# A change to a kernel

A Trainium2 kernel in raw Bass. Each change is traced through the code before it is run; then its result is given, and at the end why.

## The inputs

From the reference program:

~~~python
D_MODEL = 1024
BATCH = 1
SEQ = 512
DEPTH = 1
HGRN_KDIM = 128
HGRN_VDIM = 128
HGRN_HEADS = D_MODEL // HGRN_KDIM
HGRN_WIDTH = HGRN_HEADS * HGRN_KDIM
GLA_CHUNK = 64
SG_CHUNK = 128
SG_GROUP_CH = 128
SG_GROUPS = D_MODEL // SG_GROUP_CH
SG_WIDTH = SG_GROUPS * SG_GROUP_CH
IN_SPLITS = (HGRN_WIDTH, HGRN_WIDTH, HGRN_WIDTH, HGRN_WIDTH, HGRN_WIDTH,
             SG_WIDTH, SG_WIDTH, SG_WIDTH, D_MODEL, D_MODEL)
IN_WIDTH = 5 * HGRN_WIDTH + 3 * SG_WIDTH + 2 * D_MODEL
RMS_EPS = 1e-6
LN_EPS = 1e-5
LB_FLOOR = 1e-20
CHUNK = 64
MIX_WIDTH = D_MODEL
POOL_WIDTH = MIX_WIDTH // 2
POOL_WINDOWS = (2, 4, 8, 16)
POOL_GROUP = POOL_WIDTH // len(POOL_WINDOWS)
ATTN_HEADS = 8
HEAD_DIM = (MIX_WIDTH - POOL_WIDTH) // ATTN_HEADS
ATTN_WIDTH = ATTN_HEADS * HEAD_DIM
IDX_HEADS = 8
IDX_DIM = 64
TOPK_MAX = 256
Q_BLOCK = 128
ROPE_THETA = 10000.0
MEM_TOKENS = 256
MEM_HEADS = 4
MEM_HEAD_DIM = 128
MEM_WIDTH = MEM_HEADS * MEM_HEAD_DIM
N_GROUPS = 4
EXPERTS_PER_GROUP = 8
def setup_inputs(seed=0):
    out = dict(first_inputs(seed))
    for name, value in second_inputs(seed + 1).items():
        if name != "x":
            out[name + "_2"] = value
    return out
def setup_inputs(seed=0):
    import zlib
    import numpy as np
    out = dict(_drawn_inputs(seed))
    spreads = {}
    factors = {'ln_b': 3.783,
     'q_norm_2': 5.612,
     'k_norm_2': 4.76,
     'idx_k_norm_2': 3.475,
     'xattn_norm_2': 5.247,
     'mem_norm_2': 4.311,
     'xattn_q_norm_2': 5.267,
     'xattn_k_norm_2': 7.776,
     'router_group_b_2': 19.16,
     'router_expert_b_2': 35.247,
     'ffn_norm_2': 8.0}
    for name, (base, spread) in spreads.items():
        noise = np.random.default_rng([zlib.crc32(name.encode()), seed]).standard_normal(out[name].shape)
        drawn = base * np.exp(spread * noise) if base else spread * noise
        out[name] = __import__('jax').numpy.asarray(drawn.astype(out[name].dtype))
    for name, factor in factors.items():
        out[name] = (out[name] * factor).astype(out[name].dtype)
    return out
~~~

## The kernel

This version passes the check below. Parts that the changes do not touch are left out, as marked.

~~~python
import math
from contextlib import ExitStack
import numpy as np
import concourse.bass as bass
from concourse import mybir
ALU = mybir.AluOpType
ACT = mybir.ActivationFunctionType
AX_X = mybir.AxisListType.X
F32 = mybir.dt.float32
I32 = mybir.dt.int32
P = 128
T = 512
D = 1024
KT = D // P
# ... lines 15 to 26 left out
FF = 256
EXPERTS = 32
EPG = 8
CAP = 64
PAIRS = EXPERTS // 2
SLOT_ROUNDS = T // CAP
MORE = (SLOT_ROUNDS - 1) * EXPERTS
# ... lines 34 to 46 left out
NCOLS = sum(COLS_N.values())
QKV = 5
RING = 3
FILLS = [("v", n) for n in range(4)] + [("u", 0), ("u", 1)] + [("v", n) for n in range(4, 8)] \
    + [("u", n) for n in range(2, 8)] + [("g", n) for n in range(8)]
OPENING = 3
PER_HEAD = 2
CLOSING = len(FILLS) - OPENING - PER_HEAD * (HEADS - 1)
def mixer_units():
    units = [("p", j) for j in range(QKV)] + FILLS[:OPENING]
# ... lines 57 to 67 left out
def slot_value(unit):
    kind, n = unit
# ... lines 70 to 73 left out
    slot, before = UG_SLOT[unit]
# ... lines 75 to 77 left out
PLACES = 11
PARTS = [("g", 0, 0), ("g", 0, 1)]
# ... lines 80 to 82 left out
PART_AT = {part: n for n, part in enumerate(PARTS)}
class Chain:
    def __init__(self, eng, sem):
        self.eng, self.sem, self.n = eng, sem, 0
# ... lines 87 to 90 left out
    def restart(self):
        self.eng.wait_ge(self.sem, self.n)
        self.eng.sem_clear(self.sem)
        self.n = 0
def flat(ap):
    return ap.rearrange("p a c -> p (a c)")
class Core:
    def __init__(self, nc, ctx, dram):
        self.nc, self.ctx, self.dram = nc, ctx, dram
        self.names = 0
        self.scope, self.held = ExitStack(), []
        self.W = ctx.enter_context(nc.sbuf_tensor("weight_slots", [P, SLOTS, KT * P], F32))
        self.w_in = [ctx.enter_context(nc.semaphore(f"weight_slot_{j}")) for j in range(SLOTS)]
        self.w_n = [0] * SLOTS
        self.place_in = [ctx.enter_context(nc.semaphore(f"place_in_{i}")) for i in range(PLACES)]
    def sem(self, name):
        self.names += 1
        handle = self.scope.enter_context(self.nc.semaphore(f"{name}_{self.names}"))
        self.held.append(handle)
        return handle
    def recycle(self):
        runs = []
        for n in sorted(h.num for h in self.held):
# ... lines 114 to 152 left out
    def as_gate_up(self, i):
        return self.place(i).rearrange("p s c -> p (s c)").rearrange("p (x k c) -> p x k c", x=2, c=2 * FF)
    def as_down(self, i):
        return self.place(i).rearrange("p s c -> p (s c)").rearrange("p (x f c) -> p x f c", x=2, c=D)
    def load_gate_up(self, sp, i, pair, h):
        src = self.dram["w_gu"][bass.ds(pair, 1), :, h, :].rearrange("x p c -> p (x c)").rearrange("p (s c) -> p s c", c=KT * P)
        sp.dma_start(self.place(i), src).then_inc(self.place_in[i], 16)
# ... lines 160 to 169 stand in the diff
        for c in range(4):
            self.load_part(sp, c)
    def wide(self, j, n, c):
        return self.W[:, j:j + n, :].rearrange("p s c -> p (s c)").rearrange("p (k c) -> p k c", c=c)
def load_constants(core, ctx):
    nc = core.nc
    core.ones = ctx.enter_context(nc.sbuf_tensor("ones", [P, P], F32))
    core.ident = ctx.enter_context(nc.sbuf_tensor("ident", [P, P], F32))
    core.cols = ctx.enter_context(nc.sbuf_tensor("cols", [P, NCOLS], F32))
    core.eps = ctx.enter_context(nc.sbuf_tensor("eps", [P, 3], F32))
    core.spare = ctx.enter_context(nc.sbuf_tensor("spare", [P, 4], F32))
    core.xT = ctx.enter_context(nc.sbuf_tensor("xT", [P, KT, T], F32))
    core.hT = ctx.enter_context(nc.sbuf_tensor("hT", [P, KT, T], F32))
def col(core, name, k=0):
    c = COLS[name] + k
    return core.cols[:, c:c + 1]
def opening_stage(core, lead, rs, ahead):
    nc, dram, xT, hT = core.nc, core.dram, core.xT, core.hT
    PIECES = 4
    with ExitStack() as ctx:
        sq = ctx.enter_context(nc.sbuf_tensor("op_sq", [P, 2, T], F32))
        acc = ctx.enter_context(nc.sbuf_tensor("op_acc", [P, T], F32))
        pp = ctx.enter_context(nc.psum_tensor("op_p", [P, 2, 512], F32))
# ... lines 193 to 197 left out
        with nc.Block() as block:
            @block.sync
            def _(sp):
                sp.dma_start(core.cols[:], dram["cols"][:]).then_inc(cols_in, 16)
# ... lines 202 to 220 left out
            def _(act):
# ... lines 222 to 231 left out
                nc.scalar.activation(rs, total[:], ACT.Ln, bias=core.eps[:, 0:1], scale=1.0 / D).then_inc(rs_ready, 1)
# ... lines 233 to 255 left out
def gla_stage(core, yaT, vg, uT, gT, raw, rs1):
    nc, dram, hT = core.nc, core.dram, core.hT
    F_, B_, Q_, G_, V_ = range(QKV)
    scale = float(P) ** -0.5
    with ExitStack() as ctx:
        def sb(name, shape, dt=F32):
            return ctx.enter_context(nc.sbuf_tensor("gla_" + name, shape, dt))
        def ps(name, shape):
            return ctx.enter_context(nc.psum_tensor("gla_" + name, shape, F32))
# ... lines 265 to 278 left out
        S = sb("states", [P, 6, P])
# ... lines 280 to 706 left out
    half, n = divmod(u, 8)
    return half, n // 2 % 2, 2 * (n // 4) + n % 2
def blend_load(core, sp, m):
    u, x = divmod(m, 2)
    half, kind, pair = blend_unit(u)
    slot = 4 + 2 * (u % BLEND_RING) + x
    sp.dma_start(core.W[:, slot, :], core.dram["w_merge"][2 * pair + x, :, kind + 2 * half, :]).then_inc(core.w_in[slot], 16)
def quarter(t, tokens, tile):
    return t[:, tile, 256 * tokens:256 * tokens + 256]
def blend_stage(core, yaT, vg, uT, gT, mT, xr, ahead=()):
    nc, dram, hT = core.nc, core.dram, core.hT
    H = KT // 2
    Q = T // 2
    with ExitStack() as ctx:
        def sb(name, shape):
            return ctx.enter_context(nc.sbuf_tensor("bl_" + name, shape, F32))
# ... lines 723 to 731 left out
        pX, pY, pZ = (ctx.enter_context(nc.psum_tensor("bl_p_" + n, [P, 2, 512], F32)) for n in "xyz")
# ... lines 733 to 746 left out
        def loaded(u):
# ... lines 748 to 756 left out
        def source(u):
            half, kind, _ = blend_unit(u)
# ... lines 759 to 761 left out
        def formed(u):
            half, kind, _ = blend_unit(u)
            return (h_formed, 0) if kind == 0 else (y_formed, 4 * half)
        def target(u):
            half, kind, pair = blend_unit(u)
            return sig[:, pair % 2] if kind == 0 else mT[:, 2 * pair:2 * pair + 2] if half == 0 else val
        def number(u):
            half, kind, pair = blend_unit(u)
            return 4 * half + pair
        with nc.Block() as block:
# ... lines 772 to 786 left out
            def _(pe):
# ... lines 788 to 792 left out
                def x_first(u):
                    for j in slots(u):
                        pe.wait_ge(core.w_in[j], w0[j] + loaded(u))
# ... lines 796 to 861 left out
            def _(act):
                def first_out(u):
# ... lines 864 to 867 left out
                def both_out(u):
                    half, kind, pair = blend_unit(u)
# ... lines 870 to 903 left out
            def _(dve):
# ... lines 905 to 907 left out
                def sum_second(u):
                    for j in slots(u):
                        dve.wait_ge(core.w_in[j], w0[j] + loaded(u))
# ... lines 911 to 919 left out
                def form_12(src, own, sem, base):
                    sub(src[:, 0:H, Q:T], src[:, 0:H, Q:T], src[:, H:KT, Q:T]).then_inc(sem, 1)
                    dve.wait_ge(sem, base + 1)
                    sub(own[:, 0], src[:, 0:H, 0:Q], src[:, 0:H, Q:T]).then_inc(sem, 1)
                def form_3(src, own, sem, base):
                    dve.wait_ge(sem, base + 2)
                    sub(own[:, 1], src[:, H:KT, Q:T], own[:, 0]).then_inc(sem, 1)
                def form_4(src, own, sem):
                    sub(own[:, 2], src[:, H:KT, 0:Q], own[:, 0]).then_inc(sem, 1)
# ... lines 929 to 944 left out
                def gated(u):
                    half, kind, pair = blend_unit(u)
# ... lines 947 to 989 left out
                for u in range(BLEND_UNITS):
# ... lines 991 to 1002 left out
                    if u == 1 or u == 9:
                        src, base = (yaT, 0) if u == 1 else (uT, 4)
# ... lines 1005 to 1022 left out
def residual_stage(core, name, kt, src, x_from=None):
    nc, dram = core.nc, core.dram
    w = dram[name]
    J = 4
    with nc.psum_tensor(name + "_p", [P, J, 512], F32) as pp, nc.Block() as block:
# ... lines 1028 to 1055 left out
def residual_norm_stage(core, name, src, weight, x_from=None, first=None, rs1=None, scale=None, mem=None, before=(),
                        ahead=(), lead=(), rs=None):
    nc, dram, xT = core.nc, core.dram, core.xT
    w = dram[name]
    J = 4
    with ExitStack() as ctx:
        def sb(n, shape):
            return ctx.enter_context(nc.sbuf_tensor(f"rn_{n}{core.names}", shape, F32))
        def ps(n, shape):
            return ctx.enter_context(nc.psum_tensor(f"rn_p_{n}{core.names}", shape, F32))
# ... lines 1066 to 1078 left out
        with nc.Block() as block:
# ... lines 1080 to 1121 left out
            def _(act):
                nc.scalar.preload_act_table_set(LN_EXP)
                def inverse(out, total, eps, ready):
                    nc.scalar.activation(out, total, ACT.Ln, bias=eps, scale=1.0 / D).then_inc(ready, 1)
# ... lines 1126 to 1200 left out
def mid_stage(core, bias, v2, y2, y2T, qkT, u, rs1, ahead=()):
    nc, dram, hT = core.nc, core.dram, core.hT
    IH = 8
    KI, QI, Q, K, V, U = 0, 1, 5, 9, 13, 17
    PAD = 16
    with ExitStack() as ctx:
        def sb(n, shape):
            return ctx.enter_context(nc.sbuf_tensor("mid_" + n, shape, F32))
        def ps(n, shape):
            return ctx.enter_context(nc.psum_tensor("mid_p_" + n, shape, F32))
# ... lines 1211 to 1228 left out
        filled = [0, 0, 16, 16, 16, *[16] * 8, *[32] * NB, 32, 32]
        units = [(b, h) for b in (3, 2, 1) for h in range(IH)]
# ... lines 1231 to 1233 left out
        with nc.Block() as block:
# ... lines 1235 to 1245 left out
            def _(pe):
                def project(n, k0=0, k1=KT):
                    if k0 == 0:
                        pe.wait_ge(core.w_in[slots[n]], w0[slots[n]] + filled[n])
# ... lines 1250 to 1446 left out
def cross_stage(core, q23, kT, v, oT, rs1, ahead=()):
# ... lines 1448 to 1450 left out
    with ExitStack() as ctx:
        def sb(n, shape):
            return ctx.enter_context(nc.sbuf_tensor("cr_" + n, shape, F32))
        def ps(n, shape):
            return ctx.enter_context(nc.psum_tensor("cr_p_" + n, shape, F32))
# ... lines 1456 to 1466 left out
        with nc.Block() as block:
# ... lines 1468 to 1472 left out
            def _(pe):
# ... lines 1474 to 1497 left out
                def turn(h):
                    pe.wait_ge(n_done, h + 1)
                    for c in range(MB):
                        if h:
                            pe.wait_ge(t_out, MB * (h - 1) + c + 1)
                        for b in range(NB):
                            last = nc.tensor.transpose(pT[:, c, b * P:(b + 1) * P], pr[:, h % 2, b, c * P:(c + 1) * P],
                                                       core.ident[:])
                        last.then_inc(t_done, 1)
# ... lines 1507 to 1535 left out
            def _(act):
                chain = Chain(act, ach)
                def square(h, src):
                    if h >= 2:
                        act.wait_ge(ss_done, h - 1)
                    nc.scalar.activation(sq[:, h % 2], src, ACT.Square).then_inc(sq_done, 1)
# ... lines 1542 to 1622 left out
def sparse_attention_stage(core, qkT, v, bias, yT, first, u, y2, memT, kmT, vm, ahead=()):
    nc, dram, hT = core.nc, core.dram, core.hT
    dh, scale = 64, 64 ** -0.5
    PAD = 16
    units = [(t, b) for t in range(4) for b in range(NB - 1, -1, -1)]
    RINGP, RINGT = 3, 2
    with ExitStack() as ctx:
        def sb(n, shape):
            return ctx.enter_context(nc.sbuf_tensor("sa_" + n, shape, F32))
# ... lines 1632 to 1651 left out
        with nc.Block() as block:
# ... lines 1653 to 1661 left out
            def _(pe):
# ... lines 1663 to 1672 left out
                def turn(i):
                    t, b = units[i]
                    pe.wait_ge(n_done, i + 1)
                    for hh in range(2):
                        x = 2 * i + hh
                        if x >= RINGT:
                            pe.wait_ge(t_out, x - RINGT + 1)
                        for c in range(b + 1):
                            last = nc.tensor.transpose(pT[:, x % RINGT, c * P:(c + 1) * P],
                                                       pr[:, i % RINGP, hh, c * P:(c + 1) * P], core.ident[:])
                        last.then_inc(t_done, 1)
# ... lines 1684 to 1836 left out
            def _(dve):
# ... lines 1838 to 1883 left out
                def others(i):
# ... lines 1885 to 1894 left out
                    elif i == 11:
                        mem_normed(1)
                    elif i == 13:
                        store(2, 0)
                        pool_out(2, 1)
                    elif i == 14:
# ... lines 1901 to 1906 left out
                for i in range(len(units)):
                    norm(i)
                    if i + 2 < len(units):
                        top(i + 2)
                    others(i)
                store(3, 1)
# ... lines 1913 to 1919 stand in the diff
        own, at = room[:, at:at + math.prod(shape)], at + math.prod(shape)
        if len(shape) == 2:
            return own.rearrange("p (a b) -> p a b", b=shape[1])
        if len(shape) == 3:
            return own.rearrange("p (a b c) -> p a b c", b=shape[1], c=shape[2])
        return own
    return take
class Lot:
    def __init__(self, core, ctx):
        nc = core.nc
        self.room = ctx.enter_context(nc.sbuf_tensor("moe_room", [P, KT * P + 6 * FF + 2 * D], F32))
        self.banks = ctx.enter_context(nc.psum_tensor("moe_banks", [P, 8, 512], F32))
        kept = ctx.enter_context(nc.sbuf_tensor("moe_kept", [P, 2 * NB + CAP + 8 * NB + NB + 2 * (P + 4) + 4 + 8], F32))
        take = carve(kept[:], 0)
        self.ids, self.iota, self.unit, self.slot = take(2 * NB), take(CAP), take(2 * NB), take(2 * NB)
        self.unit_off = take(2 * NB)
        self.rs, self.rs_gate, self.rs_slot, self.rs2, self.zeros = take(NB), take(2, NB), take(2, P + 4), take(2, 2), take(8)
        self.ixc = ctx.enter_context(nc.sbuf_tensor("ex_ix", [P, 7], I32))
        self.x_stored = core.sem("x_stored")
        self.y_out, self.y_free = [core.sem("y_stored"), core.sem("y_stored")], core.sem("y_free")
        self.most_ready = core.sem("most_ready")
        self.t_done, self.ta_out, self.tb_out, self.hid_done, self.hT_done, self.ya, self.yb = (
            core.sem(n) for n in ("rows_turned", "turned_a", "turned_b", "hidden", "hiddenT", "y_a", "y_b"))
# ... lines 1943 to 1946 left out
def routing_programs(core, lot, omT, x_rows, gate, most, ixg, hg, hg_in, out):
    nc, dram, xT = core.nc, core.dram, core.xT
# ... lines 1949 to 1952 left out
    wr, br, desc, before = take(KT, 36), take(36), take(32), take(P)
# ... lines 1954 to 1957 left out
    m, at, rank, rnd = take(8, NB), take(2 * NB), take(2 * NB), take(2 * NB)
    at_slot, unit_one, unit_id = take(2 * NB, CAP), take(2 * NB, EXPERTS), take(2 * NB, EXPERTS)
# ... lines 1960 to 1962 left out
    pp, pX, pz, pt, pR, pL = (lot.banks[:, 0:2], lot.banks[:, 2:4], lot.banks[:, 4], lot.banks[:, 5], lot.banks[:, 6],
# ... lines 1964 to 1973 left out
    expo, chosen, summed, ranked, spread, listed, spread_rs, listed_rs, ix_ready, hg_clear, dch = (core.sem(n) for n in (
# ... lines 1975 to 1977 left out
    def sync(sp):
# ... lines 1979 to 1985 left out
        sp.dma_start(iota, dram["moe_iota"][:, 0:CAP]).then_inc(aux, 16)
# ... lines 1987 to 1999 left out
    def tensor(pe):
# ... lines 2001 to 2032 left out
        nc.tensor.matmul(pR[:, 0:P], before, flat(A), start=True, stop=False)
        pe.wait_ge(summed, 1)
        nc.tensor.matmul(pR[:, 0:P], core.ones[:], flat(Ac[:, 0:NB]), start=False, stop=True)
        nc.tensor.matmul(pC, core.ones[:], Ac[:, NB], start=True, stop=True).then_inc(ranked, 1)
        pe.wait_ge(spread, 1)
# ... lines 2038 to 2051 stand in the diff
        nc.scalar.preload_act_table_set(LN_EXP)
        def squares(part, lo, hi):
            if part and lo % 256 == 0:
                act.wait_ge(sq_out, part)
            own = lo % 256
            for n in range(NB):
# ... lines 2058 to 2079 left out
        nc.scalar.activation(rs, s1, ACT.Ln, bias=core.eps[:, 0:1], scale=1.0 / D).then_inc(rs_ready, 1)
# ... lines 2081 to 2088 left out
    def gpsimd(pool):
        pool.wait_ge(h_stored, 48)
        pool.wait_ge(hg_clear, 1)
        pool.wait_ge(ix_ready, 1)
# ... lines 2093 to 2095 left out
    def vector(dve):
        chain = Chain(dve, dch)
# ... lines 2098 to 2120 left out
        nc.vector.tensor_copy(zT, pz[0:36, :]).then_inc(z_out, 1)
# ... lines 2122 to 2140 left out
        chain(nc.vector.scalar_tensor_tensor(out=em, in0=O[:, 0], scalar=-3.0e30, in1=em, op0=ALU.mult,
                                             op1=ALU.add))
# ... lines 2143 to 2154 left out
        chain(nc.vector.scalar_tensor_tensor(out=unit, in0=rnd, scalar=float(EXPERTS), in1=at, op0=ALU.mult,
                                             op1=ALU.add))
        chain(nc.vector.scalar_tensor_tensor(out=slot, in0=rnd, scalar=-float(CAP), in1=rank, op0=ALU.mult,
                                             op1=ALU.add))
# ... lines 2159 to 2169 left out
        nc.vector.tensor_scalar(ixg[:, 0:PAIRS], ixg[:, 0:PAIRS], 1, None, ALU.arith_shift_right).then_inc(ix_ready, 1)
# ... lines 2171 to 2177 left out
        chain(nc.vector.scalar_tensor_tensor(out=m[:, 4], in0=m[:, 5], scalar=1.0, in1=m[:, 3], op0=ALU.add,
                                             op1=ALU.mult))
# ... lines 2180 to 2183 left out
        four, other = (t.rearrange("p (c n) e -> p c n e", n=NB) for t in (unit_one, unit_id))
        nc.vector.tensor_tensor(other, four, rs_gate.unsqueeze(3).to_broadcast([P, 2, NB, EXPERTS]),
# ... lines 2186 to 2190 left out
        chain(nc.vector.tensor_copy(rs_slot[:, :, 0:PAIRS], pz[:, 0:2 * PAIRS].rearrange("p (k u) -> p k u", k=2)))
# ... lines 2192 to 2194 left out
def expert_programs(core, lot, most, ixg, hg, hg_in, out):
    nc, dram = core.nc, core.dram
    take = carve(lot.room, 0)
    hgT, sa, hid, hidT, ys = take(KT, P), take(2, FF), take(2, FF), take(2, FF), take(2, D)
    spread_at, more_at = carve(lot.room, KT * P), carve(lot.room, KT * P + 6 * FF)
    at_slot, slot_id, slot_rs, at_unit = (spread_at(2 * NB, CAP), spread_at(2 * NB, CAP), spread_at(2 * NB, CAP),
                                          more_at(2 * NB, MORE))
# ... lines 2202 to 2215 stand in the diff
        def first_round():
            for c in range(PLACES, len(PARTS)):
                kind, u, h = PARTS[c - PLACES]
                sp.wait_ge(d_done if kind == "d" else gu_done if h else gu_half, u + 1)
                core.load_part(sp, c)
        def load_pair(e, pair):
            for h in range(2):
                core.load_gate_up(sp, gu_at[e][h], pair, h)
            return pair
        def run(r):
            first, n = r * PAIRS, PAIRS
            sp.wait_ge(gu_done, first)
            sp.wait_ge(d_done, first)
            for e in range(2):
                load_pair(e, e)
                core.load_down(sp, dn_at[e], e)
            with sp.Fori(0, n // 2 - 1) as i:
                for e in range(2):
                    done = sp.snap(i * 2 + (first + e + 1))
                    sp.wait_ge(gu_done, done)
                    pair = load_pair(e, sp.snap(i * 2 + (2 + e)))
                    sp.wait_ge(d_done, done)
# ... lines 2238 to 2240 left out
        with sp.If(sp.value_load(most[0:1, 0:1], min_val=0, max_val=T) > CAP):
            with sp.Fori(1, SLOT_ROUNDS) as r:
                run(r)
            for e in range(2):
                sp.wait_ge(y_out[e], SLOT_ROUNDS * first_out)
        for e in range(2):
            sp.wait_ge(y_out[e], first_out)
    def gpsimd(pool):
        def column(src, u):
            return src[:, u:u + 1] if isinstance(u, int) else src[:, bass.ds(u, 1)]
        def gather(u, e):
            pool.wait_ge(t_done, u + 1)
            chain(nc.gpsimd.tensor_copy(ixc[:, e:e + 1], column(ixg, u)))
            nc.gpsimd.indirect_dma_start(
                out=hg[:, e, :], out_offset=None, in_=core.h_rows[:],
                in_offset=bass.IndirectOffsetOnAxis(ap=ixc[:, e:e + 1], axis=0),
                bounds_check=T - 1, oob_is_err=False).then_inc(hg_in[e], 16)
        def scatter(u, e):
            own = ixc[:, 2 + e:3 + e]
            chain(nc.gpsimd.tensor_copy(own, column(ixg, u)))
            pool.wait_ge(ya, u + 2)
            nc.gpsimd.tensor_tensor(ixc[:, 4:5], own, own, ALU.add)
            pool.wait_ge(yb, u + 2)
            nc.gpsimd.tensor_tensor(ixc[:, 5:6], own, own, ALU.add)
            nc.gpsimd.indirect_dma_start(
                out=out[:], out_offset=bass.IndirectOffsetOnAxis(ap=ixc[:, 2 + e:3 + e], axis=0),
                in_=ys[:, e, :], in_offset=None, bounds_check=T - 1, oob_is_err=False,
                compute_op=ALU.add).then_inc(y_out[e], 16)
        def y_is_out(e, value):
            pool.wait_ge(y_out[e], value)
            nc.gpsimd.tensor_tensor(ixc[:, 6:7], ixc[:, 2 + e:3 + e], ixc[:, 2 + e:3 + e], ALU.add).then_inc(y_free, 1)
        def step(u, stored, ahead):
            if ahead:
                gather(u + 3, 0)
            y_is_out(0, stored)
            if not ahead:
                pool.wait_ge(y_free, u + 2)
            scatter(u, 1)
            if ahead:
                gather(u + 4, 1)
            y_is_out(1, stored)
            if not ahead:
# ... lines 2283 to 2302 stand in the diff
            gather(first + 3, 1)
            y_is_out(1, h * 16)
            pool.wait_ge(y_free, first + 2)
            scatter(first, 0)
            chain.restart()
            with pool.Fori(0, n // 2 - 1) as i:
                step(pool.snap(i * 2 + (first + 1)), pool.snap(i * 16 + 16 * (h + 1)), True)
            u = first + n - 1
            gather(u + 3, 0)
            y_is_out(0, (h + n // 2) * 16)
            pool.wait_ge(y_free, u + 2)
            scatter(u, 1)
            chain.restart()
        chain = Chain(pool, ix_ready)
        first_round()
        pool.wait_ge(lot.most_ready, 1)
        with pool.If(pool.value_load(most[0:1, 0:1], min_val=0, max_val=T) > CAP):
            pool.wait_ge(more_ready, 1)
# ... lines 2321 to 2326 left out
            for e in range(2):
                pool.wait_ge(hg_in[e], 16 * (SLOT_ROUNDS * PAIRS // 2 + 2 - e))
    def tensor(pe):
        def turn(u, e, seq):
            pe.wait_ge(hg_in[e], seq)
            pe.wait_ge(ta_out, u + 1)
            pe.wait_ge(tb_out, u + 1)
            for k in range(KT):
                last = nc.tensor.transpose(pT[:, k // 4, (k % 4) * P:(k % 4 + 1) * P],
                                           hg[:, e, k * P:(k + 1) * P], core.ident[:])
            last.then_inc(t_done, 1)
        def gate_up(u, e, at, w):
# ... lines 2339 to 2341 left out
            for k in range(KT):
                if k % 4 == 0:
                    pe.wait_ge(place_in[at[k // 4]], w[k // 4])
                for x in range(2):
                    rows = slice(CAP * x, CAP * x + CAP)
                    last = nc.tensor.matmul(pG[rows, e, :], hgT[:, k, rows], core.as_gate_up(at[k // 4])[:, x, k % 4, :],
                                            start=(k == 0), stop=(k == KT - 1))
                if k == KT // 2 - 1:
                    last.then_inc(gu_half, 1)
            last.then_inc(gu_done, 1)
        def turn_hidden(u, e):
            pe.wait_ge(hid_done, u + 3)
            pe.wait_ge(hT_done, u + 1)
            for f in range(FF // P):
                last = nc.tensor.transpose(pH[:, f * P:(f + 1) * P], hid[:, e, f * P:(f + 1) * P],
# ... lines 2357 to 2374 stand in the diff
            at = [PART_AT["g", u, h] for h in range(2)]
# ... lines 2376 to 2390 stand in the diff
            for n, what in enumerate((slot_id, slot_rs, at_slot)):
# ... lines 2392 to 2398 stand in the diff
            first, n = r * PAIRS, PAIRS
            h = r * (PAIRS // 2)
            def filled(at, i):
                return i * 16 + (r * (16 * (PAIRS // 2)) + 16 * (fills[at] - PAIRS // 2 + 1))
# ... lines 2403 to 2409 stand in the diff
            with pe.Fori(0, n // 2 - 1) as i:
                u = pe.snap(i * 2 + (first + 1))
                w = pe.snap(i * 16 + 16 * (h + 1))
                gate_up_at(u, 1, i)
                turn(u + 1, 0, w + 16)
                down_at(u - 1, 0, i)
                turn_hidden(u, 1)
                gate_up_at(u + 1, 0, i + 1)
                turn(u + 2, 1, w + 16)
                down_at(u, 1, i)
                turn_hidden(u + 1, 0)
# ... lines 2421 to 2423 left out
            turn_hidden(u, 1)
            down_at(u, 1, n // 2 - 1)
            turn(u + 1, 0, w + 16)
        turn(0, 0, 16)
        first_round()
        pe.wait_ge(lot.most_ready, 1)
        with pe.If(pe.value_load(most[0:1, 0:1], min_val=0, max_val=T) > CAP):
            list_rounds()
            turn(PAIRS, 0, 16 * (PAIRS // 2 + 1))
            with pe.Fori(1, SLOT_ROUNDS) as r:
                run(r)
    def scalar(act):
        def silu(u, e):
            act.wait_ge(gu_done, u + 1)
# ... lines 2438 to 2444 stand in the diff
            first, n = r * PAIRS, PAIRS
            silu(first, 0)
            with act.Fori(0, n // 2 - 1) as i:
                u = act.snap(i * 2 + (first + 1))
                silu(u, 1)
                copy_y(u - 1, 0)
                silu(u + 1, 0)
                copy_y(u, 1)
            u = first + n - 1
            silu(u, 1)
# ... lines 2455 to 2458 left out
        with act.If(act.value_load(most[0:1, 0:1], min_val=0, max_val=T) > CAP):
            with act.Fori(1, SLOT_ROUNDS) as r:
                run(r)
    def vector(dve):
        chain = Chain(dve, dch)
        def copy_rows(u, e):
            dve.wait_ge(t_done, u + 3)
            if not (isinstance(u, int) and u == 0):
                dve.wait_ge(gu_done, u)
# ... lines 2468 to 2473 left out
        def hidden(u, e):
            dve.wait_ge(silu_done, u + 1)
            if not (isinstance(u, int) and u == 0):
                dve.wait_ge(th_done, u)
            nc.vector.scalar_tensor_tensor(out=hid[:, e], in0=pG[:, e, FF:2 * FF], scalar=rs2[:, e, 1:2], in1=sa[:, e],
                                           op0=ALU.mult, op1=ALU.mult).then_inc(hid_done, 1)
        def copy_hidden(u, e):
            dve.wait_ge(th_done, u + 1)
            nc.vector.tensor_copy(hidT[:, e], pH[:, 0:FF]).then_inc(hT_done, 1)
        def copy_y(u, e):
            dve.wait_ge(d_done, u + 1)
            dve.wait_ge(y_free, u + 1)
            nc.vector.tensor_copy(ys[:, e, 512:1024], pY[:, 1, :]).then_inc(yb, 1)
        def run(r):
            first, n = r * PAIRS, PAIRS
            hidden(first, 0)
            copy_rows(first + 1, 1)
            copy_hidden(first, 0)
            with dve.Fori(0, n // 2 - 1) as i:
                u = dve.snap(i * 2 + (first + 1))
                hidden(u, 1)
                copy_rows(u + 1, 0)
                copy_y(u - 1, 0)
                copy_hidden(u, 1)
                hidden(u + 1, 0)
                copy_rows(u + 2, 1)
                copy_y(u, 1)
# ... lines 2501 to 2508 stand in the diff
        def list_rounds():
            for e in range(2):
                dve.wait_ge(y_out[e], first_out)
            def equal(out, n, value):
                return nc.vector.tensor_tensor(out, lot.iota[:, 0:n].unsqueeze(1).to_broadcast([P, 2 * NB, n]),
                                               value.unsqueeze(2).to_broadcast([P, 2 * NB, n]), ALU.is_equal)
# ... lines 2515 to 2517 left out
            chain(equal(at_slot, CAP, lot.slot))
            nc.vector.tensor_tensor(slot_id, at_slot, lot.ids.unsqueeze(2).to_broadcast([P, 2 * NB, CAP]), ALU.mult)
            nc.vector.tensor_tensor(slot_rs.rearrange("p (c n) e -> p c n e", n=NB),
                                    at_slot.rearrange("p (c n) e -> p c n e", n=NB),
                                    lot.rs.unsqueeze(1).unsqueeze(3).to_broadcast([P, 2, NB, CAP]), ALU.mult).then_inc(more_spread, 1)
            dve.wait_ge(more_spread, 1)
            gated = at_slot.rearrange("p (c n) e -> p c n e", n=NB)
            nc.vector.tensor_tensor(gated, gated, lot.rs_gate.unsqueeze(3).to_broadcast([P, 2, NB, CAP]),
                                    ALU.mult).then_inc(more_spread, 1)
            dve.wait_ge(more_listed, 1)
            chain(nc.vector.tensor_scalar(ixg[:, PAIRS:P], pL[:, 0:MORE // 2], 2.0 * T, None, ALU.add))
            nc.vector.tensor_scalar(ixg[:, PAIRS:P], ixg[:, PAIRS:P], 1, None, ALU.arith_shift_right).then_inc(more_ready, 1)
# ... lines 2530 to 2566 left out
def build(nc, dram, out):
    with ExitStack() as ctx:
        core = Core(nc, ctx, dram)
        load_constants(core, ctx)
        rs1 = ctx.enter_context(nc.sbuf_tensor("rs_final", [P, T], F32))
        core.W3 = ctx.enter_context(nc.sbuf_tensor("weight_slots_3", [P, 4, KT * P], F32))
# ... lines 2573 to 2580 left out
        with ExitStack() as first:
# ... lines 2582 to 2587 left out
            with nc.sbuf_tensor("gla_raw", [P, QKV, T], F32) as raw:
# ... lines 2589 to 2594 left out
            residual_norm_stage(core, "w_out", mT, "mix", xr, "final", rs1[:],
                                mem=memT,
                                before=[core.first_tiles("w_q", range(4, 8)), core.first_tiles("w_k", range(8, 12))],
                                ahead=[core.first_tiles("w_ki", [0]), core.first_tiles("w_qi", [1, 2, 3])],
                                lead=[y2T[:, 3], y2T[:, 4]], rs=y2T[:, 2])
        core.recycle()
        with ExitStack() as mix:
            def sb(name, shape):
                return mix.enter_context(nc.sbuf_tensor(name, shape, F32))
# ... lines 2604 to 2614 left out
            residual_norm_stage(core, "w_out2", y2T, "xattn", rs1=rs1[:], scale="final",
                                ahead=[core.first_tiles("w_xq", range(4))], lead=[omT[:, 0], omT[:, 1]], rs=omT[:, 2])
        mixer.close()
        with ExitStack() as moe:
            def sb(name, shape, dt=F32):
                return moe.enter_context(nc.sbuf_tensor(name, shape, dt))
# ... lines 2621 to 2627 left out
            hg_in = [moe.enter_context(nc.semaphore(f"rows_in_{e}")) for e in range(2)]
# ... lines 2629 to 2639 left out
def layout(inputs):
    a = {k: np.asarray(v) for k, v in inputs.items()}
    arr = {"xT": _rows(np.ascontiguousarray(a["x"][0].T))}
# ... lines 2643 to 2648 left out
    arr["b_s"] = a["b_s"][0].reshape(1, -1)
    arr["ln_w"], arr["ln_b"] = a["ln_w"], a["ln_b"]
    wa, wb = _tiles(a["w_proj_a"][0]), _tiles(a["w_proj_b"][0])
    arr["w_merge"] = np.ascontiguousarray(np.stack([w[64:72], wa, w[72:80], wb], 1).transpose(0, 2, 1, 3))
    arr["w_out"] = _tiles(a["w_out"][0])
    w2 = a["w_in_2"][0]
    t2 = _tiles(w2[:, 0:2560])
    arr["w_pool_in"], arr["w_q"], arr["w_k"], arr["w_qi"] = t2[0:4], t2[4:8], t2[8:12], t2[16:20]
    arr["w_ki"] = _tiles(np.concatenate([w2[:, 2560:2632], np.zeros((D, P - 72), w2.dtype)], 1))
    arr["w_v2"] = _rows(w2[:, 1536:2048]).reshape(P, -1)
    arr["pool_w"] = np.ascontiguousarray(a["pool_w_2"][0].transpose(1, 0, 2))
    arr["w_out2"] = _tiles(a["w_out_2"][0])
    arr["memT"] = _rows(np.ascontiguousarray(a["mem_2"][0].T))
    arr["w_xq"] = _tiles(a["xattn_wq_2"][0])
    arr["w_xk"] = _tiles(a["xattn_wkv_2"][0][:, 0:512])
    arr["w_xv"] = _rows(a["xattn_wkv_2"][0][:, 512:1024]).reshape(P, -1)
    arr["w_router"] = _rows(np.concatenate([a["router_group_w_2"][0], a["router_expert_w_2"][0]], 1)).reshape(P, -1)
# ... lines 2666 to 2674 stand in the diff
        "gnorm": _vec(a["gnorm_w"]), "final": _vec(a["final_norm_w"]), "mix": _vec(a["mix_norm_2"]),
        "pool_scale": _vec(a["pool_scale_2"]), "q_norm": np.tile(a["q_norm_2"].reshape(-1, 1), (2, 1)),
        "k_norm": np.tile(a["k_norm_2"].reshape(-1, 1), (2, 1)),
        "idx_norm": np.tile(a["idx_k_norm_2"].reshape(-1, 1), (2, 1)), "xattn": _vec(a["xattn_norm_2"]),
        "mem": _vec(a["mem_norm_2"]), "xq_norm": _vec(a["xattn_q_norm_2"]), "xk_norm": _vec(a["xattn_k_norm_2"]),
        "ffn": _vec(a["ffn_norm_2"]),
    }
    arr["cols"] = np.ascontiguousarray(np.concatenate([parts[n] for n in COLS_N], 1))
    return arr
# ... lines 2684 to 2689 left out
        half = P >> (l + 1)
        masks[:, l] = ((s[:, None] // (2 * half)) == (s[None] // (2 * half))) & ((s[:, None] // half) != (s[None] // half))
    masks[:, LEVELS] = np.eye(P)
    half = 32
# ... lines 2694 to 2718 left out
def kernel(**inputs):
# ... lines 2720 to 2723 left out
    dram = {k[3:]: nc.dram_tensor(k, v.shape, mybir.dt.from_np(v.dtype), kind="ExternalInput").ap()
# ... lines 2725 to 2729 left out
~~~

## The check

Each version is built for the chip and then run in the instruction-level simulator with its race detector on. The run must end, and the outputs must be finite and agree with the reference within bounds. A version can fail by a data race, a semaphore race, a deadlock, NaN or inf, wrong values, a read of memory that it has not written, or a refusal by the build. The simulator fills memory that was never written with NaN and refuses most reads of bytes that still belong to an earlier tile. The race detector takes semaphore waits and drains, with what follows from them, as order. Queue order serves between TensorE's matmuls and transposes, except in the row-tile case below; on another engine it does not order a compute instruction's write after an earlier compute instruction's read, whatever the distance. It also counts as data races, when nothing orders them, two engines on one PSUM bank and 32-partition quadrant, reads included; two matmuls from different row tiles of one tiling mode into one bank and quadrant; and two Pool instructions in which different Q7 cores both read or both write the same 16 partitions, the cores being counted from each operand's start partition. A wait on an engine's compute instruction covers its earlier compute instructions. Most reads of SBUF or PSUM bytes last written under another tensor's name are refused, padding included.

## Change 1, to the kernel above

~~~diff
--- before.py
+++ after.py
@@ -160,10 +160,17 @@
     def load_down(self, sp, i, pair):
         src = self.dram["w_dn"][bass.ds(pair, 1)].rearrange("x p c -> p (x c)").rearrange("p (s c) -> p s c", c=KT * P)
         sp.dma_start(self.place(i), src).then_inc(self.place_in[i], 16)
+    def load_down_half(self, sp, i, pair, half):
+        src = self.dram["w_dn"][pair].rearrange("p (x f c) -> p x f c", x=2, c=D)
+        cols = slice(half * 512, half * 512 + 512)
+        sp.dma_start(self.as_down(i)[:, :, :, cols], src[:, :, :, cols]).then_inc(self.place_in[i], 16)
     def load_part(self, sp, c):
         kind, u, h = PARTS[c]
         if kind == "g":
             self.load_gate_up(sp, c % PLACES, u, h)
+        elif u == PAIRS - 1:
+            for half in range(2):
+                self.load_down_half(sp, c % PLACES, u, half)
         else:
             self.load_down(sp, c % PLACES, u)
     def first_parts(self, sp, free):
@@ -1913,7 +1920,9 @@
     for j in (4, *range(6, SLOTS)):
         core.w_n[j] += 16
 def of_pairs(units, x):
-    return units.rearrange("p (g x m) -> p x g m", x=2, m=EPG)[:, x]
+    return units.rearrange("p (r y x m) -> p x r m y", y=2, x=2, m=EPG)[:, x]
+def in_pairs(units):
+    return units.rearrange("p (r m y) -> p r m y", y=2, m=EPG)
 def carve(room, at):
     def take(*shape):
         nonlocal at
@@ -2038,14 +2047,14 @@
         for j in range(2 * NB):
             for x in range(2):
                 units = of_pairs(unit_id[:, j], x)
-                last = nc.tensor.matmul(pL[CAP * x:CAP * x + CAP, 0:PAIRS], at_slot[:, j], units, start=(j == 0),
+                last = nc.tensor.matmul(in_pairs(pL[CAP * x:CAP * x + CAP, 0:PAIRS]), at_slot[:, j], units, start=(j == 0),
                                         stop=(j == 2 * NB - 1))
         last.then_inc(listed, 1)
         pe.wait_ge(spread_rs, 2)
         for kind, table in enumerate((unit_one, unit_id)):
             for j in range(2 * NB):
                 for x in range(2):
-                    last = nc.tensor.matmul(pz[CAP * x:CAP * x + CAP, kind * PAIRS:(kind + 1) * PAIRS], at_slot[:, j],
+                    last = nc.tensor.matmul(in_pairs(pz[CAP * x:CAP * x + CAP, kind * PAIRS:(kind + 1) * PAIRS]), at_slot[:, j],
                                             of_pairs(table[:, j], x), start=(j == 0), stop=(j == 2 * NB - 1))
         last.then_inc(listed_rs, 1)
     def scalar(act):
@@ -2202,14 +2211,14 @@
     ixc, rs2 = lot.ixc, lot.rs2
     pG, pT, pH, pY, pL = lot.banks[:, 0:2], lot.banks[:, 2:4], lot.banks[:, 4], lot.banks[:, 5:7], lot.banks[:, 7]
     y_out, y_free = lot.y_out, lot.y_free
-    ix_ready, gu_half, gu_done, silu_done, th_done, d_done, more_spread, more_listed, more_ready = (
-        core.sem(n) for n in ("ix_ready", "gate_up_half", "gate_up", "silu", "hidden_turned", "down", "spread_rounds",
+    ix_ready, gu_half, gu_done, silu_done, th_done, d_half, d_done, more_spread, more_listed, more_ready = (
+        core.sem(n) for n in ("ix_ready", "gate_up_half", "gate_up", "silu", "hidden_turned", "down_half", "down", "spread_rounds",
                               "listed_rounds", "rounds_ready"))
     t_done, ta_out, tb_out, hid_done, hT_done, ya, yb = (
         lot.t_done, lot.ta_out, lot.tb_out, lot.hid_done, lot.hT_done, lot.ya, lot.yb)
     first_out = 16 * (PAIRS // 2)
     place_in = core.place_in
-    fills = [len(range(i, len(PARTS), PLACES)) for i in range(PLACES)]
+    fills = [len(range(i, len(PARTS), PLACES)) + (i == PART_AT["d", PAIRS - 1, 0] % PLACES) for i in range(PLACES)]
     gu_at, dn_at = ((0, 1), (2, 3)), (4, 5)
     dch, ach = core.sem("dve_chain"), core.sem("act_chain")
     def sync(sp):
@@ -2283,20 +2292,32 @@
                 pool.wait_ge(y_free, u + 3)
             scatter(u + 1, 0)
             chain.restart()
+        def step_first(u, stored, ahead):
+            if ahead:
+                gather(u + 3, 0)
+            y_is_out(0, stored)
+            if not ahead:
+                pool.wait_ge(y_free, u + 2)
+            scatter(u + 1, 0)
+            if ahead:
+                gather(u + 4, 1)
+            y_is_out(1, stored)
+            if not ahead:
+                pool.wait_ge(y_free, u + 3)
+            scatter(u + 2, 1)
+            chain.restart()
         def first_round():
             gather(1, 1)
             gather(2, 0)
             gather(3, 1)
             pool.wait_ge(lot.x_stored, 16)
             scatter(0, 0)
+            scatter(1, 1)
             chain.restart()
             with pool.Fori(0, PAIRS // 2 - 2) as i:
-                step(pool.snap(i * 2 + 1), pool.snap(i * 16 + 16), True)
-            step(PAIRS - 3, first_out - 16, False)
+                step_first(pool.snap(i * 2 + 1), pool.snap(i * 16 + 16), True)
+            step_first(PAIRS - 3, first_out - 16, False)
             y_is_out(0, first_out)
-            pool.wait_ge(y_free, PAIRS + 1)
-            scatter(PAIRS - 1, 1)
-            chain.restart()
         def run(r):
             first, n = r * PAIRS, PAIRS
             h = r * (n // 2)
@@ -2357,18 +2378,17 @@
                                            core.ident[:])
             last.then_inc(th_done, 1)
         def down(u, e, at, w):
-            pe.wait_ge(place_in[at], w)
             pe.wait_ge(hT_done, u + 2)
-            pe.wait_ge(ya, u + 1)
-            pe.wait_ge(yb, u + 1)
             for half in range(2):
+                pe.wait_ge(place_in[at], w[half])
+                pe.wait_ge((ya, yb)[half], u + 1)
                 for f in range(FF // P):
                     for x in range(2):
                         rows = slice(CAP * x, CAP * x + CAP)
                         last = nc.tensor.matmul(pY[rows, half, :], hidT[:, e, f * P + CAP * x:f * P + CAP * x + CAP],
                                                 core.as_down(at)[:, x, f, half * 512:half * 512 + 512], start=(f == 0),
                                                 stop=(f == FF // P - 1))
-            last.then_inc(d_done, 1)
+                last.then_inc((d_half, d_done)[half], 1)
         def filled_first(c):
             return 16 * (c // PLACES + 1)
         def gate_up_first(u):
@@ -2376,15 +2396,18 @@
             gate_up(u, u % 2, [c % PLACES for c in at], [filled_first(c) for c in at])
         def down_first(u):
             c = PART_AT["d", u, 0]
-            down(u, u % 2, c % PLACES, filled_first(c))
+            w = filled_first(c)
+            down(u, u % 2, c % PLACES, [w, w + 16 if u == PAIRS - 1 else w])
         def first_round():
-            for u in range(PAIRS):
+            for u in range(PAIRS - 1):
                 gate_up_first(u)
-                if u + 1 < PAIRS:
-                    turn(u + 1, (u + 1) % 2, 16 * ((u + 1) // 2 + 1))
+                turn(u + 1, (u + 1) % 2, 16 * ((u + 1) // 2 + 1))
                 if u:
                     down_first(u - 1)
                 turn_hidden(u, u % 2)
+            gate_up_first(PAIRS - 1)
+            turn_hidden(PAIRS - 1, (PAIRS - 1) % 2)
+            down_first(PAIRS - 2)
             down_first(PAIRS - 1)
         def list_rounds():
             pe.wait_ge(more_spread, 2)
@@ -2392,7 +2415,7 @@
                 for j in range(2 * NB):
                     for x in range(2):
                         units = of_pairs(at_unit[:, j], x)
-                        last = nc.tensor.matmul(pL[CAP * x:CAP * x + CAP, n * (MORE // 2):(n + 1) * (MORE // 2)], what[:, j],
+                        last = nc.tensor.matmul(in_pairs(pL[CAP * x:CAP * x + CAP, n * (MORE // 2):(n + 1) * (MORE // 2)]), what[:, j],
                                                 units, start=(j == 0), stop=(j == 2 * NB - 1))
             last.then_inc(more_listed, 1)
         def run(r):
@@ -2403,7 +2426,8 @@
             def gate_up_at(u, e, i):
                 gate_up(u, e, gu_at[e], [pe.snap(filled(at, i)) for at in gu_at[e]])
             def down_at(u, e, i):
-                down(u, e, dn_at[e], pe.snap(filled(dn_at[e], i)))
+                w = pe.snap(filled(dn_at[e], i))
+                down(u, e, dn_at[e], [w, w])
             gate_up_at(first, 0, 0)
             turn(first + 1, 1, 16 * (h + 1))
             turn_hidden(first, 0)
@@ -2438,7 +2462,7 @@
             act.wait_ge(hid_done, u + 1)
             nc.scalar.activation(sa[:, e], pG[:, e, 0:FF], ACT.Silu, scale=rs2[:, e, 0:1]).then_inc(silu_done, 1)
         def copy_y(u, e):
-            act.wait_ge(d_done, u + 1)
+            act.wait_ge(d_half, u + 1)
             act.wait_ge(y_free, u + 1)
             nc.scalar.copy(ys[:, e, 0:512], pY[:, 0, :]).then_inc(ya, 1)
         def run(r):
@@ -2501,8 +2525,8 @@
                 copy_hidden(u + 1, 0)
             u = first + n - 1
             hidden(u, 1)
+            copy_hidden(u, 1)
             copy_y(u - 1, 0)
-            copy_hidden(u, 1)
             copy_y(u, 1)
             if not isinstance(r, int):
                 copy_rows(u + 1, 0)
@@ -2666,9 +2690,9 @@
     arr["router_b"] = np.concatenate([a["router_group_b_2"], a["router_expert_b_2"]], 1)
     gw, uw, dw = (a[f"expert_w_{n}_2"][0] for n in ("gate", "up", "down"))
     gu = np.concatenate([gw.reshape(EXPERTS, KT, P, FF), uw.reshape(EXPERTS, KT, P, FF)], 3)
-    arr["w_gu"] = np.ascontiguousarray(gu.reshape(2, 2, EPG, 2, KT // 2, P, 2 * FF).transpose(0, 2, 5, 3, 1, 4, 6)).reshape(
+    arr["w_gu"] = np.ascontiguousarray(gu.reshape(2, 2, EPG, 2, KT // 2, P, 2 * FF).transpose(2, 0, 5, 3, 1, 4, 6)).reshape(
         PAIRS, P, 2, -1)
-    arr["w_dn"] = np.ascontiguousarray(dw.reshape(2, 2, EPG, FF // P, P, D).transpose(0, 2, 4, 1, 3, 5)).reshape(PAIRS, P, -1)
+    arr["w_dn"] = np.ascontiguousarray(dw.reshape(2, 2, EPG, FF // P, P, D).transpose(2, 0, 4, 1, 3, 5)).reshape(PAIRS, P, -1)
     arr["w_xo"] = _tiles(a["xattn_wo_2"][0])
     parts = {
         "norm_w": _vec(a["norm_w"]), "lb": np.concatenate([_vec(a["lower_bounds"][0, 0]), _vec(a["lower_bounds"][0, 1])], 1),
~~~

### Trace

1. Hunks in order.
 - `load_down_half` and `load_part`: the `d` part of pair 15 becomes two DMAs, 16 each on one `place_in`.
 - `of_pairs`/`in_pairs`: pair numbering changes; outputs in pL and pz are viewed r, m, y.
 - Semaphores: `d_half` is added, and `fills` gains 1 for the place of pair 15.
 - Pool: `step_first` replaces `step` in the first round; `scatter(1, 1)` moves before the loop, and the tail scatter goes.
 - PE: `down` waits per half; the tail of the first round is reordered.
 - ACT `copy_y` waits on `d_half`. DVE tail order changes. Host arrays `w_gu` and `w_dn` are transposed to match.

2. Numbering. Old unit = g*16+x*8+m. New unit = r*32+y*16+x*8+m, and the pair is r*16+2m+y. Host: the reshape axes (y, x, m, ...) are transposed with m first, then y, so row 2m+y holds group 2y+x, member m. The matmul's moving view is r, m, y and its output view is r, m, y with steps 16, 2, 1, so column 2m+y gets the matching unit. MORE//2 = 112 = 7*16 divides. Weights and lists agree.

3. Do two scatters now in flight hit one row? Even pairs cover groups 0 and 1, odd pairs groups 2 and 3. One scatter holds two groups and needs unique rows, which fits a token choosing inside one group; the routing lines are left out. On that basis neighbours u and u+1 are disjoint, and u+2 waits for u through `y_is_out`. Under that reading the overlap loses no addition.

4. Scatter counts. Before the loop: 0 and 1. Trips i=0..5 give u=1,3,..,11 and scatters 2..13; `step_first(13, 112, False)` gives 14 and 15. The wait `y_out[0] >= 16` at i=0 means scatter 0, and `y_out[1] >= 16` means scatter 1. At i=3 both wait for 64, that is scatters 6 and 7. The last waits for 112, scatters 12 and 13. `y_is_out(0, 128)` covers 14, and `run(1)` has `y_is_out(1, 128)` before its first scatter, covering 15. `y_free` increments remain 15. With a start of 2, which `copy_y(2)` and the tail waits imply, it reads 15 and 16 at the tail waits. Counts are sound.

5. Deadlock? Scatter 1 needs `down(1)`, which PE issues after `turn(3)`; gather 3 is already issued. Scatter u+1 needs `turn(u+3)`, gathered first in the step. Scatter u+2 needs `turn(u+4)`, gathered before it. At the tail PE runs `gate_up(15)`, `turn_hidden(15)`, `down(14)`, `down(15)`. DVE runs `hidden(15)`, `copy_hidden(15)`, `copy_y(14)`, so `hT_done` reaches its value without `down(14)`. No cycle.

6. Pool neighbours. `y_is_out(0, stored)` issues `tensor_tensor(ixc[:, 6:7], ixc[:, 2:3], ixc[:, 2:3])`, a read of column 2. In `step_first` with `ahead` True the next code is `scatter(u + 1, 0)`, whose first instruction is `chain(nc.gpsimd.tensor_copy(own, ...))` with own = `ixc[:, 2:3]`, a write of column 2. Is anything between them? `if not ahead: pool.wait_ge(y_free, u + 2)` is skipped. The `y_out[0]` wait stands before the read, not after it. The chain's wait comes after the copy, since the instruction is built before `chain` receives it. The same-engine read and write thus have no wait between them.

7. Did the old order have this? Old: `y_is_out(0)`, `scatter(u, 1)` writing column 3 with a chain wait, `gather(u + 4, 1)` with another, then `scatter(u + 1, 0)` writing column 2. Those waits on later Pool instructions covered the read. The move put same-column scatter directly behind its reader. The same holds for column 3: `y_is_out(1, stored)` then `scatter(u + 2, 1)`. The only waits on `y_free` in `step_first`, 15 and 16, are in the non-ahead call, so that one closes and the loop trips do not.

8. Does Pool order help? The Trainium skill on the GPSIMD engine says consecutive Pool instructions are no barrier between Q7 cores, though each core takes its own share in turn and both operands start at partition 0. On silicon each core would likely read first. The check, however, does not take queue order for a write after an earlier read on this engine. At i=0, u=1, the read after scatter 0 and the write for pair 2 are unordered: a data race on `ixc` column 2.

9. Split weight load. Both halves are issued back to back and increment the same `place_in[i]`. PE waits for w, then w+16. With both DMAs in flight, the first wait can be met by a mix of the two: the Trainium skill on DMA describes exactly this, two DMAs in flight sharing one semaphore. `down` half 0 could read its columns before they land. This is a second fault, a semaphore race, at pair 15, far later than loop trip i=0.

10. `fills` for that place gains 1, so `filled` in later rounds starts 16 higher, matching the extra increment.

11. `down`: half 0 writes bank 5 after `ya >= u+1`, half 1 bank 6 after `yb >= u+1`. ACT reads bank 5 after `d_half`, DVE bank 6 after `d_done`. The halves use different banks, so engines do not meet in one. hidT[1] is rewritten by `copy_hidden(15)` after `th_done`, whose PE instruction follows `down(13)`. Clean.

12. DVE tail in `run`: `copy_hidden(u)` before `copy_y(u - 1)`. In PE's `run`, `down(u - 1)` needs `copy_hidden(u - 1)` and `copy_y(u - 2)` from DVE, both already issued, then `turn_hidden(u)` runs. No cycle.

13. Weighing. Two ordering faults stand: the unwaited write of `ixc` columns 2 and 3 in every looped trip of `step_first`, and the shared semaphore of the split load near the end of the round. The first is met earlier and lies on every schedule, so a data race is forecast, with the semaphore race as the main alternative.

Verdict before the run: it fails with a data race (chance of passing: 17 in 100).

### Result

The version failed with a data race.

~~~text
RaceCondition: Single-core race (core 0)
WRITE(ex_ix) without proper synchronization with prior op READ(ex_ix) which is Pool instruction #23, but this WRITE is only synchronized with Pool instructions through #21.
Prior Instruction I-7829 :  PL TensorTensor wait:S[y_stored_164]>=R[Pool_tmp_7826] out=[dt.int32@ex_ix_set+6:[[7, 128], [1, 1]]] in=[dt.int32@ex_ix_set+2:[[7, 128], [1, 1]], dt.int32@ex_ix_set+2:[[7, 128], [1, 1]]] op=AluOpType.add  update:S[y_free_166]++1
Current Instruction I-7830 :  PL TensorCopy out=[dt.int32@ex_ix_set+2:[[7, 128], [1, 1]]] in=[dt.int32@ix_rows_set:R[Pool_tmp_7835][[131, 128], [1, 1]]]  update:S[ix_ready_200]++1
~~~

## Trying a fix

Step 6 found it: Pool #23, I-7829, is `y_is_out(0, ...)` reading `ex_ix+2`; I-7830 is the copy in `scatter(u + 1, 0)`, synchronized only through #21. Step 7's column 3 needs the same `y_free` wait. Step 9's shared `place_in` is mended too, by an SP wait.

~~~diff
--- before.py
+++ after.py
@@ -172,4 +172,6 @@
             for half in range(2):
                 self.load_down_half(sp, c % PLACES, u, half)
+                if half == 0:
+                    sp.wait_ge(self.place_in[c % PLACES], 16 * (c // PLACES + 1))
         else:
             self.load_down(sp, c % PLACES, u)
@@ -2297,12 +2299,10 @@
                 gather(u + 3, 0)
             y_is_out(0, stored)
-            if not ahead:
-                pool.wait_ge(y_free, u + 2)
+            pool.wait_ge(y_free, u + 2)
             scatter(u + 1, 0)
             if ahead:
                 gather(u + 4, 1)
             y_is_out(1, stored)
-            if not ahead:
-                pool.wait_ge(y_free, u + 3)
+            pool.wait_ge(y_free, u + 3)
             scatter(u + 2, 1)
             chain.restart()
~~~

From the implied start of 2, `y_free` reaches 3 and 4 at u = 1, matching u + 2 and u + 3, and 15 and 16 at u = 13, so each read ends before its column is rewritten. SP issues the second weight half only after the first has landed; both increments are then ordered, and `fills` stays right. The remaining risks are the unseen start of `y_free` and a fault later in the round or in left-out lines. Chance of passing: 82 in 100.

The patched version passed the check.

The run confirms that no detected fault remains; the patched version was not run on a chip. Neither hunk was tested alone, so no run shows that the check needs the SP wait; the reason for it is step 9's reading of the two loads. The patch cures the race with a real wait in every `step_first` trip. It gives up the overlap of pair 15's two half loads, but half 0 can still start first. The start of 2 for `y_free` rests on left-out lines.

## Why change 1 failed

The check's own rule decides: on Pool, queue order does not order a write after an earlier read. In the old `step`, chained copies into other columns stood between each read and the write of its column.

On a chip no harm is expected. The Trainium skill says each core begins the next instruction after finishing its own share, both operands start at partition 0, and no printed line reads column 6.

The trace in hindsight. The forecast was right. Steps 6 and 7 decided it and hold.

Step 6 took the position of the chain's wait from a class whose body is partly left out; the message confirms it, as I-7830 shows an update and no wait. Step 3 rested on left-out routing lines. The passing run is consistent with it but does not prove it.

Step 9's second fault, two loads in flight on one `place_in`, was not reached by the failing run. The patched version does not have it: SP waits for the first half before it issues the second, so the second's increment is ordered after those that PE's first wait counts.

To carry over. When instructions of one engine other than TensorE are reordered, look for each write to bytes that an earlier instruction of that engine reads, at whatever distance. Check that a wait which covers the read, or an explicit drain, still stands between the two, even if it was put there for another instruction. Do this for every caller of a shared helper.
